# Two-layer hybrid diffusion transformer with AdaLN modulation

A Trainium2 kernel in Tile, and a series of changes to it. Each change is traced through the code, then its result is given.

The kernel runs two layers over 640 tokens (128 context, 512 latent), held feature-major in `xT` as [128, 8, 640]. Each layer projects the normalised input with `w_in`, mixes tokens in groups A, B and C into `m32`, then applies `w_out` and a gated feed-forward part whose 22 hidden blocks of 128 are taken in three slices. The operands of `product` and `product_half` are split into an F32R `hi` and `lo`, and both accumulate hi·hi, hi·lo and lo·hi in PSUM pairs of tag `B`. Beyond those that the prologue's norm uses, the modulation columns `modc` come from generators queued in `later`, advanced by `tick()` inside the products, with `while later:` to drain whatever is left. Buffers are tiles of tagged pools; Tile derives all waits from the access history and gives a tile its slot at its first write.

## The inputs

The reference program's inputs, by name, type and shape:

~~~text
x_prompt: float32 [1, 128, 1024]
x_sample: float32 [1, 512, 1024]
cache_k: float32 [1, 2, 256, 2, 64]
cache_v: float32 [1, 2, 256, 2, 64]
state_gla: float32 [1, 2, 2, 4, 32, 64]
state_delta: float32 [1, 2, 2, 4, 64, 64]
c: float32 [1, 1024]
c_ctx: float32 [1024]
w_mod: float32 [2, 1024, 6144]
b_mod: float32 [2, 6144]
norm_gains: float32 [2, 4, 1024]
w_in: float32 [2, 1024, 2608]
qk_gain: float32 [2, 2, 64]
w_gla_gate: float32 [2, 2, 16, 128]
b_gla_gate: float32 [2, 2, 128]
gla_norm: float32 [2, 64]
conv_w: float32 [2, 5, 768]
a_log: float32 [2, 2, 4]
dt_bias: float32 [2, 2, 4]
delta_norm: float32 [2, 64]
w_out: float32 [2, 1024, 1024]
w_gate: float32 [2, 1024, 2816]
w_up: float32 [2, 1024, 2816]
w_down: float32 [2, 2816, 1024]
~~~

## The kernel

This version passes the check below. Parts that the changes do not touch are left out, as marked.

~~~python
from contextlib import ExitStack
import numpy as np
import concourse.bass as bass
import concourse.tile as tile
from concourse import mybir
from concourse._compat import with_exitstack
F32 = mybir.dt.float32
F32R = mybir.dt.float32r
AF = mybir.ActivationFunctionType
ALU = mybir.AluOpType
AX = mybir.AxisListType
PSUM = bass.MemoryType.PSUM
D = 1024
DEPTH = 2
TCTX, TLAT = 128, 512
T = TCTX + TLAT
NT = T // 128
NCH = T // 64
KD = D // 128
HALF = T // 2
DFF = 2816
NFF = DFF // 128
PW = 2608
EPS = 1e-6
GRID_W = 64
OFF = dict(qa=0, ka=512, va=640, qb=768, kb=896, vb=1024, rb=1280, gcode=1536,
           qc=1568, kc=1824, vc=2080, gc=2336, bcac=2592)
C_ID, C_ONES, C_B64, C_TRI = 0, 128, 256, 384
C_TRIS, C_NEG, C_GM, C_ONE = 640, 768, 896, 960
C_SEL = 964
C_W = 966
# ... lines 32 to 67 left out
def _ap(base, off, dims):
    return bass.AP(base.tensor, base.offset + off, [list(base.ap[0])] + [list(x) for x in dims])
@with_exitstack
def tile_hybrid_dit(ctx: ExitStack, tc: tile.TileContext, I: dict, O: dict):
    nc = tc.nc
    PE, ACT, DVE, POOL, SP = nc.tensor, nc.scalar, nc.vector, nc.gpsimd, nc.sync
    cpool = ctx.enter_context(tc.tile_pool(name="cpool", bufs=1))
    npool = ctx.enter_context(tc.tile_pool(name="npool", bufs=2))
    gpool = ctx.enter_context(tc.tile_pool(name="gpool", bufs=1))
    def g20(i, dt, name):
        return gpool.tile([128, KD, T], dt, tag=f"g{i}", name=name)
# ... lines 79 to 81 left out
    def open_pool(key, name, side):
        st = ExitStack()
        pools[key] = (st, st.enter_context(tc.tile_pool(name=name, bufs=1, side=side, reuse_waits="tile")))
    def close_pool(key):
        pools.pop(key)[0].close()
    def P_(key):
        return pools[key][1]
    aspill = [nc.dram_tensor(f"aspill{l}", (6, 128, T), F32, kind="Internal").ap() for l in range(DEPTH)]
    gspill = [nc.dram_tensor(f"gspill{l}", (4, 128, T), F32, kind="Internal").ap() for l in range(DEPTH)]
    xspill = [nc.dram_tensor(f"xspill{l}", (128, KD, T), F32, kind="Internal").ap() for l in range(DEPTH)]
    psB = ctx.enter_context(tc.tile_pool(name="psB", bufs=2, space=PSUM))
    psS = ctx.enter_context(tc.tile_pool(name="psS", bufs=2, space=PSUM))
    def bigps(name="pb"):
        return psB.tile([128, 2, 512], F32, tag="B", name=name)
    def smallps(name="ps", ring="S"):
        return psS.tile([128, 512], F32, tag=ring, name=name)
    def cps(name):
        return smallps(name, "C")
    cst = cpool.tile([128, C_W], F32, name="cst")
# ... lines 101 to 111 left out
    def keep(i):
        if pinned:
            tc.keep_in_program_order(i)
        return i
    def mm(out, lhsT, rhs, start=True, stop=True):
        keep(PE.matmul(out, lhsT=lhsT, rhs=rhs, start=start, stop=stop))
    def pet(out, in_):
        n = in_.shape[0]
        keep(PE.transpose(out, in_, ident[:n, :n]))
    def tt(out, a, b, op, eng=None):
        (eng or DVE).tensor_tensor(out=out, in0=a, in1=b, op=op)
    def act(out, in_, f, **kw):
        i = keep(ACT.activation(out, in_, f, **kw))
        if f == AF.Silu:
            last_silu[0] = i.ins
        elif f == AF.Exp:
            last_exp[0] = i.ins
        return i
    last_silu, last_exp = [None], [None]
    def exp_ln_tables():
        with tc.issue_after(last_silu[0]):
            return ACT.preload_act_table_set("natural_log_exp_and_others").ins
    def split(hi, lo, src):
        act(hi, src, AF.Copy)
        tt(lo, src, hi.bitcast(F32), ALU.subtract)
    def padd(out, a, b):
        POOL.tensor_tensor(out=out, in0=a, in1=b, op=ALU.add)
    def bcl(ap, n):
        return ap.unsqueeze(len(ap.shape)).to_broadcast(list(ap.shape) + [n])
    def bc1(ap, n):
        return ap.unsqueeze(1).to_broadcast([ap.shape[0], n] + list(ap.shape[1:]))
    def load_cols(rows_list, n, name):
        r = P_("w0").tile([128, 128], F32, tag="rows", name=name + "_r", bufs=4)
        at = 0
        for src, k in rows_list:
            SP.dma_start(out=r[at:at + k, :], in_=src)
            at += k
        ps = smallps()
        pet(ps[:, :n], r[:n, :])
        c = cpool.tile([128, n], F32, name=name)
        DVE.tensor_copy(c, ps[:, :n])
        return c
# ... lines 154 to 156 left out
    WB = [2, 2]
    xT = P_("x").tile([128, KD, T], F32, tag="xT", name="xT")
    open_pool("io", "io_in", "left")
    for i in range(NT):
        xr = P_("io").tile([128, D], F32, tag="xrow", name="xr", bufs=5)
        SP.dma_start(out=xr, in_=I["x_prompt"][0] if i == 0 else I["x_sample"][0, (i - 1) * 128:i * 128, :])
        for g in range(2):
            ps = smallps()
            for k in range(4):
                pet(ps[:, k * 128:(k + 1) * 128], xr[:, (g * 4 + k) * 128:(g * 4 + k + 1) * 128])
            o = xT[:, g * 4:g * 4 + 4, i * 128:(i + 1) * 128]
            src = ps.rearrange("p (k t) -> p k t", t=128)
            if g == 0:
                DVE.tensor_copy(o, src)
            else:
                act(o, src, AF.Copy)
    close_pool("io")
    crow = P_("w0").tile([128, 128], F32, tag="rows", name="crow", bufs=4)
    SP.dma_start(out=crow[0:8, :], in_=I["c_ctx"].rearrange("(k p) -> k p", p=128))
    SP.dma_start(out=crow[8:16, :], in_=I["c"][0].rearrange("(k p) -> k p", p=128))
    csil = P_("w0").tile([128, 128], F32, tag="rows", name="csil", bufs=4)
    act(csil[:16, :], crow[:16, :], AF.Silu)
    ps = smallps()
    pet(ps[:, :16], csil[:16, :])
    cond = cpool.tile([128, KD, 32], F32, name="cond")
    DVE.memset(cond, 0.0)
    DVE.tensor_copy(cond[:, :, 0:2], ps[:, :16].rearrange("p (c k) -> p k c", c=2))
    gains = load_cols([(I["norm_gains"].rearrange("l i (k p) -> (l i k) p", p=128), 64)], 64, "gains")
    bmod = load_cols([(I["b_mod"].rearrange("l (j p) -> (l j) p", p=128), 96)], 96, "bmod")
    modc = [cpool.tile([128, 48, 2], F32, name=f"modc{l}") for l in range(DEPTH)]
    MQ = SP
    regions = []
    def mod_steps(l, nb, ring="S", early=False):
        ps = smallps("pmod", ring)
        wp = P_("w0" if early else "w")
        kn, bufs = (4, 14) if early else (2, 2)
        for kh in range(KD // kn):
            if regions:
                raw = regions[0].rearrange("p (k n) -> p k n", k=kn)
                regions.append(regions.pop(0))
            else:
                raw = wp.tile([128, kn, 256], F32, tag="mraw", name="mraw", bufs=bufs)
            (SP if early else MQ).dma_start(out=raw, in_=I["w_mod"][l, kh * kn * 128:(kh + 1) * kn * 128, nb * 256:(nb + 1) * 256]
                         .rearrange("(k p) n -> p k n", p=128))
            for i in range(kn):
                k = kh * kn + i
                j = k % 4
                mm(ps[32 * j:32 * j + 32, :256], cond[:, k, :], raw[:, i, :], start=(k < 4), stop=(k >= 4))
            if not early:
                yield
        rows = wp.tile([128, 256], F32, tag="mrows", name="mrows", bufs=2 if early else 1)
        act(rows, ps[:, :256], AF.Copy)
        yield
        ps2 = (bigps("pmodt")[:, 0, :4] if early else ps[:, 256:260]).rearrange("p (j r) -> p j r", r=2)
        for j in range(2):
            mm(ps2[:, j, :], rows[:, j * 128:(j + 1) * 128], sel)
        tt(modc[l][:, nb * 2:nb * 2 + 2, :], ps2, bcl(bmod[:, l * 48 + nb * 2:l * 48 + nb * 2 + 2], 2), ALU.add)
    def mod_gemv(chunks, hold):
        for l, c in chunks:
            acc = P_("w").tile([128, 2, 512], F32, tag="macc", name="macc", bufs=2)
            for k in range(KD):
                raw = P_("w").tile([128, 512], F32, tag="mraw", name="mraw", bufs=3)
                SP.dma_start(out=raw, in_=I["w_mod"][l, k * 128:(k + 1) * 128, c * 512:(c + 1) * 512])
                for s in range(2):
                    if k == 0:
                        DVE.tensor_scalar(out=acc[:, s, :], in0=raw, scalar1=cond[:, k, s:s + 1], scalar2=None,
                                          op0=ALU.mult)
                    else:
                        DVE.scalar_tensor_tensor(out=acc[:, s, :], in0=raw, scalar=cond[:, k, s:s + 1],
                                                 in1=acc[:, s, :], op0=ALU.mult, op1=ALU.add)
                if k % 4 < hold:
                    yield
                yield
            ps = smallps("pmod", "C")
            for j in range(4):
                for s in range(2):
                    mm(ps[:, 2 * j + s:2 * j + s + 1], acc[:, s, j * 128:(j + 1) * 128], ones[:, 0:1])
            tt(modc[l][:, c * 4:c * 4 + 4, :], ps[:, :8].rearrange("p (j s) -> p j s", s=2),
               bcl(bmod[:, l * 48 + c * 4:l * 48 + c * 4 + 4], 2), ALU.add)
            yield
    def pair2(ap, p, b):
        return ap[:, 2 * p:2 * p + 2, halves[b]]
    class SumSq:
        def __init__(self):
            self.acc = npool.tile([128, HALF], F32, tag="acc", name="acc")
            self.n = 0
        def add(self, src):
            sq = npool.tile([128, 2, HALF], F32, tag="sq", name="sq", bufs=3)
            act(sq, src, AF.Square)
            self.n += 1
            if self.n == 1:
                padd(self.acc, sq[:, 0, :], sq[:, 1, :])
            elif self.n < 4:
                for i in range(2):
                    padd(self.acc, self.acc, sq[:, i, :])
            else:
                self.last = sq
        def rstd(self):
            ps = smallps("prs")
            for i, a in enumerate((self.acc, self.last[:, 0, :], self.last[:, 1, :])):
                mm(ps[:, :HALF], ones, a, start=(i == 0), stop=(i == 2))
            r = npool.tile([128, HALF], F32, tag="hr", name="rstd", bufs=2)
            act(r, ps[:, :HALF], AF.Ln, scale=1.0 / D, bias=epsc)
            act(r, r, AF.Exp, scale=-0.5)
            return r
    def gain_cols(l, gi, j, plus, ks=slice(0, KD), a=None):
        if a is None:
            a = npool.tile([128, KD, 2], F32, tag=f"acol{int(plus)}", name="acol")
        ak = a[:, ks, :]
        g = bcl(gains[:, (l * 4 + gi) * 8 + ks.start:(l * 4 + gi) * 8 + ks.stop], 2)
        tt(ak, modc[l][:, j * 8 + ks.start:j * 8 + ks.stop, :], g, ALU.mult)
        if plus:
            tt(ak, ak, g, ALU.add)
        return a
    def pre_norm_pair(l, b, x, r, a, shift_j, hh, hl, p, u):
        for i in range(2):
            k = 2 * p + i
            for t0, t1, s in segs[b]:
                c = slice(t0 - b * HALF, t1 - b * HALF)
                t = slice(t0, t1)
                sh = modc[l][:, shift_j * 8 + k, s:s + 1]
                DVE.scalar_tensor_tensor(out=u[:, i, c], in0=x[:, k, t], scalar=a[:, k, s:s + 1],
                                         in1=r[:, c], op0=ALU.mult, op1=ALU.mult)
                act(hh[:, k, t], u[:, i, c], AF.Identity, bias=sh)
                DVE.scalar_tensor_tensor(out=hl[:, k, t], in0=u[:, i, c], scalar=sh,
                                         in1=hh[:, k, t].bitcast(F32), op0=ALU.add, op1=ALU.subtract)
    def pre_norm(l, b, x, acc, a, shift_j, hh, hl, y):
        r = acc.rstd()
        for p in range(KD // 2):
            pre_norm_pair(l, b, x, r, a, shift_j, hh, hl, p, pair2(y, p, b))
    def post_norm(b, x, y, acc, a, nacc):
        r = acc.rstd()
        for p in range(KD // 2):
            u = pair2(y, p, b)
            tt(u, u, bc1(r, 2), ALU.mult)
            for i in range(2):
                k = 2 * p + i
                for t0, t1, s in segs[b]:
                    xs = x[:, k, t0:t1]
                    DVE.scalar_tensor_tensor(out=xs, in0=u[:, i, t0 - b * HALF:t1 - b * HALF], scalar=a[:, k, s:s + 1],
                                             in1=xs, op0=ALU.mult, op1=ALU.add)
            if nacc is not None:
                nacc.add(pair2(x, p, b))
    started = []
    def hot():
        return tc.high_priority() if started else ExitStack()
    def wsplit(raw, K, n):
        with hot():
            hi = P_("w").tile([128, 8, 128], F32R, tag="whi", name="whi", bufs=WB[1])
            lo = P_("w").tile([128, 8, 128], F32R, tag="wlo", name="wlo", bufs=WB[1])
            act(hi[:, :K, :n], raw[:, :K, :n], AF.Copy)
            tt(lo[:, :K, :n], raw[:, :K, :n], hi[:, :K, :n].bitcast(F32), ALU.subtract)
        return hi, lo
    def wload(src, K, name="wraw"):
        with hot():
            raw = P_("w").tile([128, 8, 128], F32, tag="wraw", name=name, bufs=WB[0])
            SP.dma_start(out=raw[:, :K, :], in_=src.rearrange("(k p) n -> p k n", p=128))
        return wsplit(raw, K, 128)
    later = []
    def tick():
        if later and next(later[0], later) is later:
            later.pop()
    def product(w, xh, xl, K, M=128):
        hi, lo = w
        ps = bigps("pmm")
        for W, xs in ((hi, (xh, xl)), (lo, (xh,))):
            for k in range(K):
                if k % (K // 2) == 0:
                    tick()
                for X in xs:
                    for b in range(2):
                        mm(ps[:M, b, :HALF], W[:, k, :M], X[:, k, b * HALF:(b + 1) * HALF],
                           start=(k == 0 and W is hi and X is xh),
                           stop=(k == K - 1 and W is lo))
        return ps
    def product_half(ws, xh, xl, K, b):
        ps = bigps("pmm")
        for i, (hi, lo) in enumerate(ws):
            for W, xs in ((hi, (xh, xl)), (lo, (xh,))):
                for k in range(K):
                    if k == 0:
                        tick()
                    for X in xs:
                        mm(ps[:, i, :HALF], W[:, k, :], X[:, k, halves[b]], start=(k == 0 and W is hi and X is xh),
                           stop=(k == K - 1 and W is lo))
        return ps
    def half2(ap):
        return ap.rearrange("p (b t) -> p b t", b=2)
    def head_rstd(src, inv, name, ring="S"):
        sq = npool.tile([128, T], F32, tag="sq", name="hsq", bufs=3)
        act(sq, src, AF.Square)
        for hs in halves:
            ps = smallps("phn", ring)
            mm(ps[:, :HALF], bones, sq[:, hs])
            r = npool.tile([128, HALF], F32, tag="hr", name=name, bufs=2)
            act(r, ps[:, :HALF], AF.Ln, scale=inv, bias=epsc)
            act(r, r, AF.Exp, scale=-0.5)
            yield hs, r
# ... lines 355 to 362 left out
    with tc.issue_after(exp_ln_tables()):
        r0 = [xacc[b].rstd() for b in range(2)]
        a1 = None
        for at in range(8):
# ... lines 367 to 369 left out
            if at % 2:
                p = at // 2
                a1 = gain_cols(0, 0, 1, True, slice(2 * p, 2 * p + 2), a1)
                u = npool.tile([128, 2, HALF], F32, tag="sq", name="u", bufs=3)
                pre_norm_pair(0, 0, xT, r0[0], a1, 0, hh, hl, p, u)
        pinned.clear()
        for p in range(KD // 2):
            u = npool.tile([128, 2, HALF], F32, tag="sq", name="u", bufs=3)
# ... lines 378 to 380 left out
    hr = P_("w0").tile([128, 128], F32, tag="rows", name="hr", bufs=4)
# ... lines 382 to 388 left out
    hgain = cpool.tile([128, 8], F32, name="hgain")
    DVE.tensor_copy(hgain, hps[:, :8])
    qgain = cpool.tile([128, 2], F32, name="qgain")
    DVE.tensor_scalar(out=qgain, in0=hgain[:, 0:4:2], scalar1=0.125, scalar2=None, op0=ALU.mult)
    alog = cpool.tile([128, 16], F32, name="alog")
    SP.dma_start(out=alog, in_=I["a_log"].rearrange("l d h -> (l d h)").partition_broadcast(128))
    dtb = cpool.tile([128, 2, 8], F32, name="dtb")
    SP.dma_start(out=dtb.rearrange("p l x -> p (l x)"),
                 in_=I["dt_bias"].rearrange("l d h -> (l d h)").partition_broadcast(128))
    nea = cpool.tile([128, 2, 8], F32, name="nea")
# ... lines 399 to 401 left out
    for l in range(DEPTH):
        w = cpool.tile([64, 256], F32, name=f"wgg{l}")
# ... lines 404 to 408 left out
    for l in range(DEPTH):
        SP.dma_start(out=xspill[l], in_=xT)
        if l:
            close_pool("f")
# ... lines 413 to 418 left out
        else:
            close_pool("w0")
        WB[:] = [2, 2]
        open_pool("mix", f"mix{l}", "left")
        mp = P_("mix")
        def p5(tag, name):
            return mp.tile([128, 1280], F32, tag=tag, name=name)
        def t2(name, dt=F32):
            return mp.tile([128, T], dt, tag="t2", name=name, bufs=3)
        def small(shape, tag, bufs=2):
            return mp.tile(shape, F32, tag=tag, name=tag, bufs=bufs)
        open_pool("inv", f"inv{l}", "left")
        def t5(name):
            return P_("inv").tile([128, 1280], F32, tag="t5", name=name, bufs=6)
        if l == 0:
            for i in range(2):
                regions.append(P_("w").tile([128, 512], F32, tag="mraw", name="mraw", bufs=2))
            for d in ("TPT0","TPT1"):
                z = p5(d, "mraws")
                regions += [z[:, 0:512], z[:, 512:1024]]
            later.append(m for nb in range(8, 20) for m in mod_steps(0, nb))
        def proj(col):
            return product(wload(I["w_in"][l, :, col:col + 128], KD), hh, hl, KD)
        def to_token(dst, src, j, ring="S"):
            for i0, n in ((0, 4), (4, 1)):
                pt = smallps("ptok", ring)
                for i in range(n):
                    pet(pt[:, i * 128:(i + 1) * 128], src[:, (i0 + i) * 128:(i0 + i + 1) * 128])
                act(dst[:, i0:i0 + n, j * 128:(j + 1) * 128],
                    pt[:, :n * 128].rearrange("p (i e) -> p i e", e=128), AF.Copy)
        def to_units(dst, src, j):
            for i0, n in ((0, 4), (4, 1)):
                pt = cps("ptok")
                for i in range(n):
                    pet(pt[:, i * 128:(i + 1) * 128], src[:, (i0 + i) * 128:(i0 + i + 1) * 128])
                pv = pt[:, :n * 128].rearrange("p (i e) -> p i e", e=128)
                for p in range(2):
                    for x in range(2):
                        o = dst[64 * x:64 * x + 64, 2 * i0 + p:2 * (i0 + n):2, j, :]
                        v = pv[64 * p:64 * p + 64, :, 64 * x:64 * x + 64]
                        if p == x:
# ... lines 460 to 462 left out
        kq = mp.tile([128, 2560], F32, tag="kq", name="kq").rearrange("p (j c t) -> p j c t", j=2, c=2)
# ... lines 464 to 503 left out
        with tc.high_priority():
            raw = P_("w").tile([128, 8, 128], F32, tag="wraw", name="wsm", bufs=WB[0])
# ... lines 506 to 511 left out
        gsm = mp.tile([128, T], F32, tag="gsm", name="gsm")
# ... lines 513 to 546 left out
        E = [P_("inv").tile([128, 1280], F32, tag=f"E{d}", name="E").rearrange("p (u t) -> p u t", u=20)
# ... lines 548 to 587 left out
        A = E
# ... lines 589 to 611 left out
        for jj in range(31):
            n, m = 31 - jj, jj + 1
            tvs = []
            for d in range(2):
                j = jj if d == 0 else 31 - jj
                r0, c0 = (j + 1, 0) if d == 0 else (0, j)
                tv = P_("inv").tile([128, 256], F32, tag=f"fs{d}", name="fs")[:, :n * m].rearrange("p (a b) -> p a b", a=n)
# ... lines 619 to 622 left out
        TPT = []
        for d in range(2):
            f, g = d, 1 - d
            TD = t5("TD")[:, :1024].rearrange("p (u t) -> p u t", u=32)
# ... lines 627 to 632 left out
            Y = t5("Y")[:, :T].rearrange("p (u s) -> p u s", u=20)
# ... lines 634 to 656 left out
        qb = mp.tile([128, T], F32, tag="qb", name="qb")
        ps = proj(OFF["qb"])
        act(half2(qb), ps[:, :, :HALF], AF.Copy, scale=32.0 ** -0.5)
        kb = mp.tile([128, T], F32, tag="kb", name="kb")
        ps = proj(OFF["kb"])
        act(half2(kb), ps[:, :, :HALF], AF.Copy)
        vtb = p5("vtb", "vtb").rearrange("p (i e) -> p i e", i=NT)
        for j in range(2):
            vb = t2("vb")
            ps = proj(OFF["vb"] + 128 * j)
            act(half2(vb), ps[:, :, :HALF], AF.Copy)
            to_token(vtb, vb, j)
        for j in (4, 5, 0, 1, 2, 3):
            z = t2("za")
            ps = proj(OFF["qa"] + 128 * j)
            act(half2(z), ps[:, :, :HALF], AF.Copy)
            SP.dma_start(out=aspill[l][j], in_=z)
        while later:
            tick()
        regions.clear()
        close_pool("w")
        m32 = g20(0, F32, "m32")
        kv = g20(1, F32, "kv").rearrange("p k t -> p (k t)")
        open_pool("a", f"ap{l}", "right")
        open_pool("b", f"bp{l}", "left")
        bp = P_("b")
        def gated_out(k0, gcol, g0):
            for j in range(2):
                o = m32[:, k0 + j, :]
                gate = t2("gate")
                SP.dma_start(out=gate, in_=gspill[l][g0 + j])
                for hs, r in head_rstd(o, 1.0 / 64.0, "orstd"):
                    DVE.scalar_tensor_tensor(out=o[:, hs], in0=o[:, hs], scalar=gcol, in1=r,
                                             op0=ALU.mult, op1=ALU.mult)
                    tt(o[:, hs], o[:, hs], gate[:, hs], ALU.mult)
        def group_a():
            ap = P_("a")
            ropet = ap.tile([128, 1024], F32, tag="rope", name="rope")
            SP.dma_start(out=ropet, in_=I["rope"])
            cos, sin = ropet[:, 0:512], ropet[:, 512:1024]
            def rope(x):
                xl = x[:, TCTX:T]
                rot = npool.tile([128, T], F32, tag="sq", name="rot", bufs=3)[:, :512]
                DVE.stream_shuffle(out=rot, in_=xl, mask=[(i + 16) % 32 for i in range(32)])
                tt(rot, rot, sin, ALU.mult)
                tt(xl, xl, cos, ALU.mult)
                tt(xl, xl, rot, ALU.add)
            kA, vA = t2("kA"), t2("vA")
            SP.dma_start(out=kA, in_=aspill[l][4])
            SP.dma_start(out=vA, in_=aspill[l][5])
            for hs, r in head_rstd(kA, 1.0 / 64.0, "krstd"):
                DVE.scalar_tensor_tensor(out=kA[:, hs], in0=kA[:, hs], scalar=hgain[:, 2 * l + 1:2 * l + 2], in1=r,
                                         op0=ALU.mult, op1=ALU.mult)
            V = ap.tile([128, 7, 128], F32, tag="V", name="V")
# ... lines 711 to 714 left out
            ko = ap.tile([128, 128], F32, tag="nr", name="ko", bufs=2)
# ... lines 716 to 726 left out
            KH, KL = [], []
# ... lines 728 to 739 left out
            for j in range(4):
# ... lines 741 to 747 left out
                qs = ap.tile([128, 2, T], F32R, tag="qs", name="qs", bufs=2)
# ... lines 749 to 753 left out
                for qt in range(NT):
                    nk, wb, nb = (1, 128, 1) if qt == 0 else (6, 384, 2)
                    kt0 = 0 if qt == 0 else 128
                    rs = ap.tile([128, 2], F32, tag="rs", name="rs", bufs=2)
                    PT, pS = [], []
                    for x in range(2):
# ... lines 760 to 766 left out
                        nm = ap.tile([128, 1], F32, tag="nm", name="nm", bufs=2)
                        DVE.tensor_reduce(out=nm, in_=ps[:, :nb, :wb], axis=AX.XY, op=ALU.max, negate=True)
                        Pm = ap.tile([128, 768], F32, tag="Pm", name="Pm", bufs=2)
                        act(Pm[:, :nk * 128].rearrange("p (b t) -> p b t", b=nb), ps[:, :nb, :wb], AF.Exp,
                            bias=nm, accum_out=rs[:, x:x + 1])
                        pT = ap.tile([128, 6, 128], F32, tag="PT", name="PT", bufs=2)
# ... lines 773 to 784 left out
                    ri = ap.tile([128, 2], F32, tag="ri", name="ri", bufs=2)
# ... lines 786 to 788 left out
                    nr = ap.tile([128, 128], F32, tag="nr", name="nr", bufs=2)
# ... lines 790 to 792 left out
        def decays():
            for d in range(2):
                e = bp.tile([128, 1280], F32, tag=f"eg{d}", name="eg").rearrange("p (j t) -> p j t", j=2)
                for j in range(2):
                    for i0, n in ((0, 4), (4, 1)):
                        ps = cps("peg")
                        for i in range(n):
                            for x in range(2):
                                h = 4 * d + 2 * j + x
                                mm(ps[64 * x:64 * x + 64, i * 128:(i + 1) * 128],
                                   gC[:, i0 + i, h:h + 1].to_broadcast([128, 64]), tri[d])
                        act(e[:, j, i0 * 128:(i0 + n) * 128], ps[:, :n * 128], AF.Exp)
                eg.append(e)
        def group_c():
            oC = m32[:, 6:8, :]
            S = {}
# ... lines 809 to 875 left out
        def group_b():
            def b2(name):
                return bp.tile([128, T], F32, tag="b2", name=name, bufs=6)
            gl = bp.tile([128, 1280], F32, tag="gl", name="gl").rearrange("p (i x) -> p i x", i=NT)
# ... lines 880 to 891 left out
            dg = bp.tile([128, T], F32, tag="dgB", name="dgB").rearrange("p (i h t) -> p i h t", i=NT, h=4)
            SB = bp.tile([128, 1280], F32, tag="SB", name="SB").rearrange("p (d c v) -> p d c v", d=2, c=NCH)
# ... lines 894 to 904 left out
            att = bp.tile([128, 1280], F32, tag="gl", name="attB").rearrange("p (i h t) -> p i h t", i=NT, h=4)
            for d in range(2):
# ... lines 907 to 915 left out
                q = bp.tile([128, T], F32, tag=f"qI{d}", name="qI")
# ... lines 917 to 925 left out
                for seq in orders:
                    for c in (seq if seq is orders[0] else seq[:-1]):
                        P = slice(64 * (c % 2), 64 * (c % 2) + 64)
# ... lines 929 to 982 left out
            for p in range(2):
                for f in range(2):
                    r = slice(p * 64 + 32 * f, p * 64 + 32 * f + 32)
                    act(att[r, :, :, 32 * f:32 * f + 32].rearrange("p i h t -> p (i h) t"),
                        dg[r].rearrange("p i h t -> p (i h) t"), AF.Copy)
            oB = m32[:, 4:6, :]
            for i0, n in ((0, 4), (4, 1)):
                pn = [smallps("pon") for _ in range(2)]
                for h in range(4):
                    half = slice(64 * (h % 2), 64 * (h % 2) + 64)
                    r = slice(32 * h, 32 * h + 32)
                    for c in range(2 * n):
                        z = 2 * i0 + c
                        for d in range(2):
                            mm(pn[h // 2][half, c * 64:(c + 1) * 64], SB[r, d, z, :], qI[d][r, z * 64:(z + 1) * 64],
                               start=(d == 0), stop=(d == 1))
                for j in range(2):
                    act(oB[:, j, i0 * 128:(i0 + n) * 128], pn[j][:, :n * 128], AF.Copy)
                for p in range(2):
                    pi = smallps("poi")
                    P = slice(64 * p, 64 * p + 64)
                    for i in range(n):
                        for h in range(4):
                            half = slice(64 * (h % 2), 64 * (h % 2) + 64)
                            z = (i * 2 + h // 2) * 64
                            mm(pi[half, z:z + 64], vtb[P, i0 + i, 64 * h:64 * h + 64], att[P, i0 + i, h, :])
                    for j in range(2):
                        oj = oB[:, j, i0 * 128:(i0 + n) * 128].rearrange("p (i q t) -> p i q t", q=2, t=64)[:, :, p, :]
                        pj = pi[:, :n * 128].rearrange("p (i j t) -> p i j t", j=2, t=64)[:, :, j, :]
                        tt(oj, pj, oj, ALU.add)
                    yield
        def outs(k0, gain, g0):
            gated_out(k0, hgain[:, gain + l:gain + l + 1], g0)
        eg = []
        A, B, C = group_a(), group_b(), group_c()
        for _ in A:
            pass
        decays()
        for _ in C:
            pass
        for _ in B:
            pass
        outs(4, 4, 0)
        outs(6, 6, 2)
        order.close()
        close_pool("b")
        close_pool("mix")
        close_pool("a")
        open_pool("x", f"xp{l}", "left")
        xT = P_("x").tile([128, KD, T], F32, tag="xT", name="xT")
        SP.dma_start(out=xT, in_=xspill[l])
        open_pool("f", f"ffn{l}", "left")
        open_pool("w", f"wp_ffn{l}", "right")
        open_pool("m", f"yp{l}", "right")
        fp = P_("f")
        def fsplit(name):
            return [fp.tile([128, KD, T], F32R, tag=t, name=name + t) for t in ("fh", "fl")]
        WB[:] = [2, 5 if l + 1 < DEPTH else 6]
        mhh, mhl = fsplit("m")
        for k in range(KD):
            split(mhh[:, k, :], mhl[:, k, :], m32[:, k, :])
        def run_units(units, ahead, load, step, between=None):
            first, last = ahead
            n = len(units)
            seq = []
            for g in ([units[:first]] if first else []) + [[u] for u in units[first:n - last]] + \
                    ([units[n - last:]] if last else []):
                seq += [(u, b) for b in range(2) for u in g]
            W = {}
            for at, (u, b) in enumerate(seq):
                if between is not None and at == len(seq) - last:
                    between()
                if u not in W:
                    W[u] = load(u)
                step(u, b, W[u])
        y = P_("m").tile([128, KD, T], F32, tag="y", name="y")
        acc = [SumSq() for _ in range(2)]
        def w_out_load(p):
            return [wload(I["w_out"][l, :, n * 128:(n + 1) * 128], KD) for n in (2 * p, 2 * p + 1)]
        def w_out_step(p, b, ws):
            ps = product_half(ws, mhh, mhl, KD, b)
            with hot():
                act(pair2(y, p, b), ps[:, :, :HALF], AF.Copy)
                acc[b].add(pair2(y, p, b))
        hh, hl = g20(0, F32R, "hh"), g20(1, F32R, "hl")
        a0, a1 = gain_cols(l, 1, 2, False), gain_cols(l, 2, 4, True)
        def turn(b):
            xacc = SumSq()
            post_norm(b, xT, y, acc[b], a0, xacc)
            pre_norm(l, b, xT, xacc, a1, 3, hh, hl, y)
        run_units(list(range(4)), (0, 3), w_out_load, w_out_step, lambda: turn(0))
        turn(1)
        last_norm = last_exp[0]
        if l + 1 < DEPTH:
            later.append(mod_gemv([(l, 10), (l, 11)] + [(l + 1, c) for c in range(12)], 2))
        y = P_("m").tile([128, KD, T], F32, tag="y", name="yf")
        for f0, f1 in ((0, 8), (8, 16), (16, 22)):
            fh, fl = fsplit("f")
            if f1 == NFF:
                acc = [SumSq() for _ in range(2)]
            def up_load(j):
                return [wload(I[w][l, :, j * 128:(j + 1) * 128], KD) for w in ("w_gate", "w_up")]
            def up_step(j, b, ws):
                ps = product_half(ws, hh, hl, KD, b)
                sg_ = fp.tile([128, HALF], F32, tag="sg", name="sg", bufs=2)
                with tc.issue_after(last_norm):
                    act(sg_, ps[:, 0, :HALF], AF.Silu)
                tt(sg_, ps[:, 1, :HALF], sg_, ALU.mult)
                split(fh[:, j - f0, halves[b]], fl[:, j - f0, halves[b]], sg_)
            def down_load(p):
                return [wload(I["w_down"][l, f0 * 128:f1 * 128, n * 128:(n + 1) * 128], f1 - f0)
                        for n in (2 * p, 2 * p + 1)]
            def down_step(p, b, ws):
                ps = product_half(ws, fh, fl, f1 - f0, b)
                if f0 == 0:
                    act(pair2(y, p, b), ps[:, :, :HALF], AF.Copy)
                else:
                    tt(pair2(y, p, b), ps[:, :, :HALF], pair2(y, p, b), ALU.add)
                if f1 == NFF:
                    acc[b].add(pair2(y, p, b))
            run_units(list(range(f0, f1)), (2 if f0 == 0 else 0, 0), up_load, up_step)
            if f1 < NFF:
                run_units(list(range(4)), (0, 0), down_load, down_step)
        if l + 1 < DEPTH:
            while later:
                tick()
            hh, hl = g20(0, F32R, "hh"), g20(1, F32R, "hl")
            a1 = gain_cols(l + 1, 0, 1, True)
        a0 = gain_cols(l, 3, 5, False)
        tables = ExitStack()
        def turn(b):
            if b == 0:
                tables.enter_context(tc.issue_after(exp_ln_tables()))
            xacc = SumSq() if l + 1 < DEPTH else None
            post_norm(b, xT, y, acc[b], a0, xacc)
            if l + 1 < DEPTH:
                pre_norm(l + 1, b, xT, xacc, a1, 0, hh, hl, y)
        run_units(list(range(4)), (0, 3), down_load, down_step, lambda: turn(0))
        turn(1)
        tables.close()
    close_pool("f")
    close_pool("m")
    close_pool("w")
    open_pool("io", "io_out", "left")
    for i in range(NT):
        xr = P_("io").tile([128, D], F32, tag="xrow", name="yr", bufs=3)
        for g in range(2):
            ps = smallps()
            for k in range(4):
                pet(ps[:, k * 128:(k + 1) * 128], xT[:, g * 4 + k, i * 128:(i + 1) * 128])
            if g == 0:
                DVE.tensor_copy(xr[:, :512], ps)
# ... lines 1135 to 1139 left out
_INS = ["x_prompt", "x_sample", "cache_k", "cache_v", "state_gla", "state_delta", "c", "c_ctx", "w_mod", "b_mod",
        "norm_gains", "w_in", "qk_gain", "w_gla_gate", "b_gla_gate", "gla_norm", "conv_w", "a_log", "dt_bias",
        "delta_norm", "w_out", "w_gate", "w_up", "w_down"]
_OUTS = [("y_prompt", (1, TCTX, D)), ("y_sample", (1, TLAT, D)),
         ("new_cache_k", (1, DEPTH, TCTX, 2, 64)), ("new_cache_v", (1, DEPTH, TCTX, 2, 64)),
         ("new_state_gla", (1, DEPTH, 2, 4, 32, 64)), ("new_state_delta", (1, DEPTH, 2, 4, 64, 64))]
def kernel(**inputs):
# ... lines 1147 to 1152 left out
    for name, a in named.items():
        arrays[f"in_{name}_dram"] = a
        I[name] = nc.dram_tensor(f"in_{name}_dram", a.shape, mybir.dt.from_np(a.dtype), kind="ExternalInput").ap()
    for name, shape in _OUTS:
        O[name] = nc.dram_tensor(f"out_{name}_dram", shape, F32, kind="ExternalOutput").ap()
# ... lines 1158 to 1162 left out
~~~

## The check

Each version is built for the chip and then run in the instruction-level simulator with its race detector on. The run must end, and the outputs must be finite and agree with the reference within bounds. A version can fail by a data race (a PSUM bank conflict among them), a semaphore race, a deadlock, NaN or inf, wrong values, a read of memory that it has not written, or a refusal by the build. The simulator fills memory that was never written with NaN and refuses most reads of bytes that still belong to an earlier tile. Tile gives a tile its slot at its first write; tiles of one tag take their slots in the order in which the code first writes them, while other ready work may be reordered; a deadlock over slots is found when the kernel is built.

## Change 1, to the kernel above

~~~diff
--- before.py
+++ after.py
@@ -1074,7 +1074,7 @@
         turn(1)
         last_norm = last_exp[0]
         if l + 1 < DEPTH:
-            later.append(mod_gemv([(l, 10), (l, 11)] + [(l + 1, c) for c in range(12)], 2))
+            later.append(m for nb in range(24) for m in mod_steps(l + 1, nb, "C"))
         y = P_("m").tile([128, KD, T], F32, tag="y", name="yf")
         for f0, f1 in ((0, 8), (8, 16), (16, 22)):
             fh, fl = fsplit("f")
~~~

For the layers that have a successor, the change replaces the `mod_gemv` generator queued in `later`, which listed chunks of layers `l` and `l + 1`, with `mod_steps(l + 1, nb, "C")` over 24 blocks. Two things are to be checked: whether every column of `modc[l]` that `gain_cols(l, 3, 5, False)` reads has been written, and whether the `mraw` and `mrows` tiles of `mod_steps` fit in pool `w`.

`gain_cols(l, 3, 5, False)` reads `modc[l]` at `j * 8`, columns 40 to 47. Block `nb` of `mod_steps` writes columns `nb * 2` and `nb * 2 + 1`, so the layer-0 queue over `range(8, 20)` covers columns 16 to 39 of `modc[0]`. The prologue's norm uses columns 0 to 15 only. Chunk `c` of the removed list wrote four columns from `c * 4`, so `(l, 10)` and `(l, 11)` were the writers of 40 to 47. The new generator passes `l + 1` to all 24 blocks, so its 48 columns all land in `modc[1]`.

In pool `w`, `regions` is empty after `regions.clear()`, so a block takes two `mraw` slots of 2 KiB and one `mrows` slot of 1 KiB. These 5 KiB replace 14 KiB of `macc` and `mraw`, so the room suffices.

In layer 0 the reads of columns 16 to 39 by `gain_cols(l, 1, 2, False)`, `gain_cols(l, 2, 4, True)` and shift 3 find written data. After `while later:`, the multiply in `gain_cols(l, 3, 5, False)` reads columns of `modc[0]` that no line has written.

Verdict: it reads memory that it has not written, or goes out of bounds.

Result: the version read memory that it had not written, or went out of bounds.

~~~text
RuntimeError: Attempt to read data for sbuf tensor modc0_178 (id: 20) accessed memory that's uninitialized
~~~

## Change 2, to the kernel above

~~~diff
--- before.py
+++ after.py
@@ -185,6 +185,10 @@
     bmod = load_cols([(I["b_mod"].rearrange("l (j p) -> (l j) p", p=128), 96)], 96, "bmod")
     modc = [cpool.tile([128, 48, 2], F32, name=f"modc{l}") for l in range(DEPTH)]
     MQ = SP
+    def w_mod_tiles():
+        for _ in range(2):
+            P_("w").tile([128, 2, 256], F32, tag="mraw", name="mraw", bufs=2)
+        P_("w").tile([128, 256], F32, tag="mrows", name="mrows", bufs=1)
     regions = []
     def mod_steps(l, nb, ring="S", early=False):
         ps = smallps("pmod", ring)
@@ -211,11 +215,15 @@
         for j in range(2):
             mm(ps2[:, j, :], rows[:, j * 128:(j + 1) * 128], sel)
         tt(modc[l][:, nb * 2:nb * 2 + 2, :], ps2, bcl(bmod[:, l * 48 + nb * 2:l * 48 + nb * 2 + 2], 2), ALU.add)
-    def mod_gemv(chunks, hold):
+    def mod_gemv(chunks, hold, z):
+        accs = [z[:, 1024 * i:1024 * i + 1024].rearrange("p (s n) -> p s n", s=2) for i in range(2)]
+        raws = [z[:, 2048 + 512 * i:2560 + 512 * i] for i in range(6)]
         for l, c in chunks:
-            acc = P_("w").tile([128, 2, 512], F32, tag="macc", name="macc", bufs=2)
+            acc = accs[0]
+            accs.append(accs.pop(0))
             for k in range(KD):
-                raw = P_("w").tile([128, 512], F32, tag="mraw", name="mraw", bufs=3)
+                raw = raws[0]
+                raws.append(raws.pop(0))
                 SP.dma_start(out=raw, in_=I["w_mod"][l, k * 128:(k + 1) * 128, c * 512:(c + 1) * 512])
                 for s in range(2):
                     if k == 0:
@@ -245,10 +253,10 @@
             act(sq, src, AF.Square)
             self.n += 1
             if self.n == 1:
-                padd(self.acc, sq[:, 0, :], sq[:, 1, :])
+                tt(self.acc, sq[:, 0, :], sq[:, 1, :], ALU.add)
             elif self.n < 4:
                 for i in range(2):
-                    padd(self.acc, self.acc, sq[:, i, :])
+                    tt(self.acc, self.acc, sq[:, i, :], ALU.add)
             else:
                 self.last = sq
         def rstd(self):
@@ -300,14 +308,13 @@
     started = []
     def hot():
         return tc.high_priority() if started else ExitStack()
-    def wsplit(raw, K, n):
+    def wsplit(raw, K, n, home=None):
         with hot():
-            hi = P_("w").tile([128, 8, 128], F32R, tag="whi", name="whi", bufs=WB[1])
-            lo = P_("w").tile([128, 8, 128], F32R, tag="wlo", name="wlo", bufs=WB[1])
+            hi, lo = home or [P_("w").tile([128, 8, 128], F32R, tag=t, name=t, bufs=WB[1]) for t in ("whi", "wlo")]
             act(hi[:, :K, :n], raw[:, :K, :n], AF.Copy)
             tt(lo[:, :K, :n], raw[:, :K, :n], hi[:, :K, :n].bitcast(F32), ALU.subtract)
         return hi, lo
-    def wload(src, K, name="wraw"):
+    def wload(src, K, name="wraw", home=None):
         with hot():
             raw = P_("w").tile([128, 8, 128], F32, tag="wraw", name=name, bufs=WB[0])
             SP.dma_start(out=raw[:, :K, :], in_=src.rearrange("(k p) n -> p k n", p=128))
@@ -436,7 +443,7 @@
             for d in ("TPT0","TPT1"):
                 z = p5(d, "mraws")
                 regions += [z[:, 0:512], z[:, 512:1024]]
-            later.append(m for nb in range(8, 20) for m in mod_steps(0, nb))
+            later.append(m for nb in range(8, 24) for m in mod_steps(0, nb))
         def proj(col):
             return product(wload(I["w_in"][l, :, col:col + 128], KD), hh, hl, KD)
         def to_token(dst, src, j, ring="S"):
@@ -1035,9 +1042,11 @@
         open_pool("w", f"wp_ffn{l}", "right")
         open_pool("m", f"yp{l}", "right")
         fp = P_("f")
+        if l + 1 < DEPTH:
+            w_mod_tiles()
         def fsplit(name):
             return [fp.tile([128, KD, T], F32R, tag=t, name=name + t) for t in ("fh", "fl")]
-        WB[:] = [2, 5 if l + 1 < DEPTH else 6]
+        WB[:] = [2, 6]
         mhh, mhl = fsplit("m")
         for k in range(KD):
             split(mhh[:, k, :], mhl[:, k, :], m32[:, k, :])
@@ -1074,7 +1083,7 @@
         turn(1)
         last_norm = last_exp[0]
         if l + 1 < DEPTH:
-            later.append(mod_gemv([(l, 10), (l, 11)] + [(l + 1, c) for c in range(12)], 2))
+            later.append(m for nb in range(24) for m in mod_steps(l + 1, nb, "C"))
         y = P_("m").tile([128, KD, T], F32, tag="y", name="yf")
         for f0, f1 in ((0, 8), (8, 16), (16, 22)):
             fh, fl = fsplit("f")
~~~

The change computes modulation with `mod_steps` alone, adds `w_mod_tiles`, moves the `SumSq` additions to `DVE`, gives `wsplit` an optional `home`, and sets `WB` to `[2, 6]`. Two things are to be checked: whether the blocks queued in `later` write all `modc` columns before they are read, and whether pool `w` has room and free slots for `mraw` and `mrows` after `w_mod_tiles`.

In layer 0 `later` receives blocks 8 to 23. Block `nb` writes columns `nb * 2` and `nb * 2 + 1`, hence columns 16 to 47 of `modc[0]`, and all of them are traced by the end of the `while later:` ahead of `regions.clear()`, before the feed-forward part. There `gain_cols` with `j` of 2, 4 and 5 and shift 3 read within 16 to 47. The second queue runs 24 blocks for `l + 1`, all 48 columns of `modc[1]`, and is drained before `gain_cols(l + 1, 0, 1, True)`. Every read follows its writer.

The tiles of `w_mod_tiles` are never written, so they hold no slot; their counts, 2 and 1, are those `mod_steps` passes, and `mod_gemv` is not called. Pool `w` needs 8 KiB for `wraw`, 48 for `whi` and `wlo`, 4 for `mraw` and 1 for `mrows`: 61 KiB, against 62 in the kernel above. An `mraw` slot frees after its two matmuls and `mrows` after the two matmuls with `sel`, neither needing a later block.

`home` stays `None`, and `DVE` forms the same fp32 sums in `SumSq`.

Verdict: it passes the check.

Result: the version passed the check.

## Change 3, on top of change 2

~~~diff
--- before.py
+++ after.py
@@ -185,10 +185,6 @@
     bmod = load_cols([(I["b_mod"].rearrange("l (j p) -> (l j) p", p=128), 96)], 96, "bmod")
     modc = [cpool.tile([128, 48, 2], F32, name=f"modc{l}") for l in range(DEPTH)]
     MQ = SP
-    def w_mod_tiles():
-        for _ in range(2):
-            P_("w").tile([128, 2, 256], F32, tag="mraw", name="mraw", bufs=2)
-        P_("w").tile([128, 256], F32, tag="mrows", name="mrows", bufs=1)
     regions = []
     def mod_steps(l, nb, ring="S", early=False):
         ps = smallps("pmod", ring)
@@ -318,7 +314,11 @@
         with hot():
             raw = P_("w").tile([128, 8, 128], F32, tag="wraw", name=name, bufs=WB[0])
             SP.dma_start(out=raw[:, :K, :], in_=src.rearrange("(k p) n -> p k n", p=128))
-        return wsplit(raw, K, 128)
+        return wsplit(raw, K, 128, home)
+    def spare_homes():
+        z = g20(1, F32R, "wspare").rearrange("p k t -> p (k t)")
+        z = [z[:, 1024 * i:1024 * i + 1024].rearrange("p (k n) -> p k n", n=128) for i in range(4)]
+        return [(z[0], z[1]), (z[2], z[3])]
     later = []
     def tick():
         if later and next(later[0], later) is later:
@@ -443,7 +443,7 @@
             for d in ("TPT0","TPT1"):
                 z = p5(d, "mraws")
                 regions += [z[:, 0:512], z[:, 512:1024]]
-            later.append(m for nb in range(8, 24) for m in mod_steps(0, nb))
+            later.append(m for nb in range(8, 20) for m in mod_steps(0, nb))
         def proj(col):
             return product(wload(I["w_in"][l, :, col:col + 128], KD), hh, hl, KD)
         def to_token(dst, src, j, ring="S"):
@@ -1042,8 +1042,6 @@
         open_pool("w", f"wp_ffn{l}", "right")
         open_pool("m", f"yp{l}", "right")
         fp = P_("f")
-        if l + 1 < DEPTH:
-            w_mod_tiles()
         def fsplit(name):
             return [fp.tile([128, KD, T], F32R, tag=t, name=name + t) for t in ("fh", "fl")]
         WB[:] = [2, 6]
@@ -1056,7 +1054,8 @@
             seq = []
             for g in ([units[:first]] if first else []) + [[u] for u in units[first:n - last]] + \
                     ([units[n - last:]] if last else []):
-                seq += [(u, b) for b in range(2) for u in g]
+                late = g[-1:] + g[:-1] if last and g[-1] == units[-1] else g
+                seq += [(u, 0) for u in g] + [(u, 1) for u in late]
             W = {}
             for at, (u, b) in enumerate(seq):
                 if between is not None and at == len(seq) - last:
@@ -1067,25 +1066,29 @@
         y = P_("m").tile([128, KD, T], F32, tag="y", name="y")
         acc = [SumSq() for _ in range(2)]
         def w_out_load(p):
-            return [wload(I["w_out"][l, :, n * 128:(n + 1) * 128], KD) for n in (2 * p, 2 * p + 1)]
+            return [wload(I["w_out"][l, :, n * 128:(n + 1) * 128], KD, home=spare[n % 2] if p == 3 else None)
+                    for n in (2 * p, 2 * p + 1)]
         def w_out_step(p, b, ws):
             ps = product_half(ws, mhh, mhl, KD, b)
             with hot():
                 act(pair2(y, p, b), ps[:, :, :HALF], AF.Copy)
                 acc[b].add(pair2(y, p, b))
+        spare = spare_homes()
         hh, hl = g20(0, F32R, "hh"), g20(1, F32R, "hl")
         a0, a1 = gain_cols(l, 1, 2, False), gain_cols(l, 2, 4, True)
         def turn(b):
             xacc = SumSq()
             post_norm(b, xT, y, acc[b], a0, xacc)
             pre_norm(l, b, xT, xacc, a1, 3, hh, hl, y)
-        run_units(list(range(4)), (0, 3), w_out_load, w_out_step, lambda: turn(0))
+        run_units(list(range(4)), (0, 4), w_out_load, w_out_step, lambda: turn(0))
         turn(1)
         last_norm = last_exp[0]
         if l + 1 < DEPTH:
-            later.append(m for nb in range(24) for m in mod_steps(l + 1, nb, "C"))
+            SP.dma_start(out=xspill[l + 1], in_=xT)
+            z = P_("x").tile([128, KD, T], F32, tag="xT", name="mgemv").rearrange("p k t -> p (k t)")
+            later.append(mod_gemv([(l, 10), (l, 11)] + [(l + 1, c) for c in range(12)], 2, z))
         y = P_("m").tile([128, KD, T], F32, tag="y", name="yf")
-        for f0, f1 in ((0, 8), (8, 16), (16, 22)):
+        for f0, f1 in ((0, 6), (6, 14), (14, 22)):
             fh, fl = fsplit("f")
             if f1 == NFF:
                 acc = [SumSq() for _ in range(2)]
@@ -1099,25 +1102,31 @@
                 tt(sg_, ps[:, 1, :HALF], sg_, ALU.mult)
                 split(fh[:, j - f0, halves[b]], fl[:, j - f0, halves[b]], sg_)
             def down_load(p):
-                return [wload(I["w_down"][l, f0 * 128:f1 * 128, n * 128:(n + 1) * 128], f1 - f0)
-                        for n in (2 * p, 2 * p + 1)]
+                return [wload(I["w_down"][l, f0 * 128:f1 * 128, n * 128:(n + 1) * 128], f1 - f0,
+                              home=spare[n % 2] if f1 == NFF and p == 3 else None) for n in (2 * p, 2 * p + 1)]
             def down_step(p, b, ws):
                 ps = product_half(ws, fh, fl, f1 - f0, b)
                 if f0 == 0:
                     act(pair2(y, p, b), ps[:, :, :HALF], AF.Copy)
+                elif f1 < NFF:
+                    tt(pair2(y, p, b), ps[:, :, :HALF], pair2(y, p, b), ALU.add)
                 else:
-                    tt(pair2(y, p, b), ps[:, :, :HALF], pair2(y, p, b), ALU.add)
-                if f1 == NFF:
-                    acc[b].add(pair2(y, p, b))
-            run_units(list(range(f0, f1)), (2 if f0 == 0 else 0, 0), up_load, up_step)
+                    with hot():
+                        tt(pair2(y, p, b), ps[:, :, :HALF], pair2(y, p, b), ALU.add)
+                        acc[b].add(pair2(y, p, b))
+            run_units(list(range(f0, f1)), (3 if f0 == 0 else 0, 0), up_load, up_step)
             if f1 < NFF:
                 run_units(list(range(4)), (0, 0), down_load, down_step)
         if l + 1 < DEPTH:
             while later:
                 tick()
-            hh, hl = g20(0, F32R, "hh"), g20(1, F32R, "hl")
+            xT = P_("x").tile([128, KD, T], F32, tag="xT", name="xT")
+            SP.dma_start(out=xT, in_=xspill[l + 1])
             a1 = gain_cols(l + 1, 0, 1, True)
         a0 = gain_cols(l, 3, 5, False)
+        spare = spare_homes()
+        if l + 1 < DEPTH:
+            hh, hl = g20(0, F32R, "hh"), g20(1, F32R, "hl")
         tables = ExitStack()
         def turn(b):
             if b == 0:
@@ -1126,7 +1135,7 @@
             post_norm(b, xT, y, acc[b], a0, xacc)
             if l + 1 < DEPTH:
                 pre_norm(l + 1, b, xT, xacc, a1, 0, hh, hl, y)
-        run_units(list(range(4)), (0, 3), down_load, down_step, lambda: turn(0))
+        run_units(list(range(4)), (0, 4), down_load, down_step, lambda: turn(0))
         turn(1)
         tables.close()
     close_pool("f")
~~~

The change restores `mod_gemv` on `xT`'s slot, spilling `xT` to `xspill[l + 1]`, and runs four-unit tails with unit 3's weights in `spare_homes`. Two things are to be checked: whether unit 3's last reads of `wspare` can finish before `turn(0)` needs `hl` in the same slot, and whether `xT` is reloaded intact after `mgemv` releases its slot.

With `(0, 4)`, `run_units` traces units 0, 1, 2, 3 for half 0, calls `between()`, then traces 3, 0, 1, 2 for half 1. Units 0 to 2 fill the six `whi` and six `wlo` slots; unit 3's four views take 4096 of the 5120 elements of `wspare`, tag `g1`. In `turn(0)` the first write of `hl` waits for step (3, 1). That step reads `mhh`, `mhl` (or `fh`, `fl`) and `wspare`, and needs the `B` slot that (2, 0) gives up when evacuated into `y`. Its matmuls depend on nothing in `turn(0)`, so they issue while `hl` waits.

The spill to `xspill[l + 1]` follows `turn(1)`. `mgemv` shares the single `xT` slot, so its first DMA waits for the spill and the norms. Its two accumulators of 1024 and six buffers of 512 fill exactly 5120 elements. The up and down steps themselves use neither `xT` nor `mgemv`. By the end of `while later:` the last use of `mgemv` is traced; the reload then waits for that slot and for the spilled bytes. The second `turn` looks `xT` up when called and gets the reloaded tile.

Verdict: it passes the check.

Result: the version passed the check.

## Change 4, on top of change 3

~~~diff
--- before.py
+++ after.py
@@ -134,8 +134,6 @@
     def split(hi, lo, src):
         act(hi, src, AF.Copy)
         tt(lo, src, hi.bitcast(F32), ALU.subtract)
-    def padd(out, a, b):
-        POOL.tensor_tensor(out=out, in0=a, in1=b, op=ALU.add)
     def bcl(ap, n):
         return ap.unsqueeze(len(ap.shape)).to_broadcast(list(ap.shape) + [n])
     def bc1(ap, n):
@@ -1066,14 +1064,12 @@
         y = P_("m").tile([128, KD, T], F32, tag="y", name="y")
         acc = [SumSq() for _ in range(2)]
         def w_out_load(p):
-            return [wload(I["w_out"][l, :, n * 128:(n + 1) * 128], KD, home=spare[n % 2] if p == 3 else None)
-                    for n in (2 * p, 2 * p + 1)]
+            return [wload(I["w_out"][l, :, n * 128:(n + 1) * 128], KD) for n in (2 * p, 2 * p + 1)]
         def w_out_step(p, b, ws):
             ps = product_half(ws, mhh, mhl, KD, b)
             with hot():
                 act(pair2(y, p, b), ps[:, :, :HALF], AF.Copy)
                 acc[b].add(pair2(y, p, b))
-        spare = spare_homes()
         hh, hl = g20(0, F32R, "hh"), g20(1, F32R, "hl")
         a0, a1 = gain_cols(l, 1, 2, False), gain_cols(l, 2, 4, True)
         def turn(b):
~~~

The change removes `padd`, and `w_out_load` now takes all its weight tiles from pool `w` instead of placing unit 3's in `spare_homes`. Two things are to be checked: whether the `whi` and `wlo` tiles that `run_units` keeps alive with `(0, 4)` can all get slots under `WB[1]`, and whether `spare` is bound before `down_load` uses it.

`run_units(list(range(4)), (0, 4), ...)` makes one group: steps (0, 0), (1, 0), (2, 0), (3, 0), then `turn(0)`, then (3, 1), (0, 1), (1, 1), (2, 1). A unit loads two matrices, each taking one `whi` and one `wlo`, and `WB[1]` is 6. Units 0 to 2 take all six slots and keep them, because their half-1 steps read the weights again.

Unit 3's first `wload` fills `wraw`, and its `act(hi...)` needs a seventh `whi` slot. The first to free is unit 0's, after the matmuls of (0, 1). Those write a `bigps` tile of tag `B`, first written in code order behind the `B` tiles of (3, 0) and (3, 1). Both of these begin with unit 3's first `hi`, the tile that waits. The circle is closed, and the build finds it. Unit 3's two `wraw` tiles also stay unread, so later loads stall, and `xT` stays held against `mgemv`.

`spare` is only indexed when `f1 == NFF and p == 3`, after the remaining `spare = spare_homes()`, so that place holds. `padd` has no printed caller left.

Verdict: it deadlocks.

Result: the version deadlocked.

~~~text
DeadlockException: Deadlock detected!
Tile wraw_6088 (needed by I-6089, InstDMACopy from kernel.py::314) is waiting for a slot of tag 'wraw' (without tag= or offset=, a tile's tag is its name) of pool 'wp_ffn0' (bufs=2); all of that tag's slots are held by wraw_5646, wraw_5652.
Tile mgemv_6084 (needed by I-6101, InstDMACopy from kernel.py::221) is waiting for a slot of tag 'xT' of pool 'xp0' (bufs=1); all of that tag's slots are held by xT_5410.
Tile whi_5648 (needed by I-5650, InstActivation from kernel.py::124) is waiting for a slot of tag 'whi' (without tag= or offset=, a tile's tag is its name) of pool 'wp_ffn0' (bufs=6); all of that tag's slots are held by whi_5451, whi_5457, whi_5516, whi_5522, whi_5582, whi_5588.
If the tiles on a line above must be live at the same time, raise bufs= for their tag or give some of them another tag.
[cut]
~~~

## Change 5, to the kernel above

~~~diff
--- before.py
+++ after.py
@@ -185,6 +185,10 @@
     bmod = load_cols([(I["b_mod"].rearrange("l (j p) -> (l j) p", p=128), 96)], 96, "bmod")
     modc = [cpool.tile([128, 48, 2], F32, name=f"modc{l}") for l in range(DEPTH)]
     MQ = SP
+    def w_mod_tiles():
+        for _ in range(2):
+            P_("w").tile([128, 2, 256], F32, tag="mraw", name="mraw", bufs=2)
+        P_("w").tile([128, 256], F32, tag="mrows", name="mrows", bufs=1)
     regions = []
     def mod_steps(l, nb, ring="S", early=False):
         ps = smallps("pmod", ring)
@@ -211,29 +215,9 @@
         for j in range(2):
             mm(ps2[:, j, :], rows[:, j * 128:(j + 1) * 128], sel)
         tt(modc[l][:, nb * 2:nb * 2 + 2, :], ps2, bcl(bmod[:, l * 48 + nb * 2:l * 48 + nb * 2 + 2], 2), ALU.add)
-    def mod_gemv(chunks, hold):
-        for l, c in chunks:
-            acc = P_("w").tile([128, 2, 512], F32, tag="macc", name="macc", bufs=2)
-            for k in range(KD):
-                raw = P_("w").tile([128, 512], F32, tag="mraw", name="mraw", bufs=3)
-                SP.dma_start(out=raw, in_=I["w_mod"][l, k * 128:(k + 1) * 128, c * 512:(c + 1) * 512])
-                for s in range(2):
-                    if k == 0:
-                        DVE.tensor_scalar(out=acc[:, s, :], in0=raw, scalar1=cond[:, k, s:s + 1], scalar2=None,
-                                          op0=ALU.mult)
-                    else:
-                        DVE.scalar_tensor_tensor(out=acc[:, s, :], in0=raw, scalar=cond[:, k, s:s + 1],
-                                                 in1=acc[:, s, :], op0=ALU.mult, op1=ALU.add)
-                if k % 4 < hold:
-                    yield
-                yield
-            ps = smallps("pmod", "C")
-            for j in range(4):
-                for s in range(2):
-                    mm(ps[:, 2 * j + s:2 * j + s + 1], acc[:, s, j * 128:(j + 1) * 128], ones[:, 0:1])
-            tt(modc[l][:, c * 4:c * 4 + 4, :], ps[:, :8].rearrange("p (j s) -> p j s", s=2),
-               bcl(bmod[:, l * 48 + c * 4:l * 48 + c * 4 + 4], 2), ALU.add)
-            yield
+    def w_mod_block(l, nb, ring="S"):
+        for _ in mod_steps(l, nb, ring):
+            pass
     def pair2(ap, p, b):
         return ap[:, 2 * p:2 * p + 2, halves[b]]
     class SumSq:
@@ -305,7 +289,7 @@
             hi = P_("w").tile([128, 8, 128], F32R, tag="whi", name="whi", bufs=WB[1])
             lo = P_("w").tile([128, 8, 128], F32R, tag="wlo", name="wlo", bufs=WB[1])
             act(hi[:, :K, :n], raw[:, :K, :n], AF.Copy)
-            tt(lo[:, :K, :n], raw[:, :K, :n], hi[:, :K, :n].bitcast(F32), ALU.subtract)
+            tt(lo[:, :K, :n], raw[:, :K, :n], hi[:, :K, :n].bitcast(F32), ALU.subtract, POOL)
         return hi, lo
     def wload(src, K, name="wraw"):
         with hot():
@@ -436,7 +420,7 @@
             for d in ("TPT0","TPT1"):
                 z = p5(d, "mraws")
                 regions += [z[:, 0:512], z[:, 512:1024]]
-            later.append(m for nb in range(8, 20) for m in mod_steps(0, nb))
+            later.append(m for nb in range(8, 24) for m in mod_steps(0, nb))
         def proj(col):
             return product(wload(I["w_in"][l, :, col:col + 128], KD), hh, hl, KD)
         def to_token(dst, src, j, ring="S"):
@@ -1035,9 +1019,11 @@
         open_pool("w", f"wp_ffn{l}", "right")
         open_pool("m", f"yp{l}", "right")
         fp = P_("f")
+        if l + 1 < DEPTH:
+            w_mod_tiles()
         def fsplit(name):
             return [fp.tile([128, KD, T], F32R, tag=t, name=name + t) for t in ("fh", "fl")]
-        WB[:] = [2, 5 if l + 1 < DEPTH else 6]
+        WB[:] = [2, 6]
         mhh, mhl = fsplit("m")
         for k in range(KD):
             split(mhh[:, k, :], mhl[:, k, :], m32[:, k, :])
@@ -1074,7 +1060,7 @@
         turn(1)
         last_norm = last_exp[0]
         if l + 1 < DEPTH:
-            later.append(mod_gemv([(l, 10), (l, 11)] + [(l + 1, c) for c in range(12)], 2))
+            later.append(m for nb in range(24) for m in mod_steps(l + 1, nb, "C"))
         y = P_("m").tile([128, KD, T], F32, tag="y", name="yf")
         for f0, f1 in ((0, 8), (8, 16), (16, 22)):
             fh, fl = fsplit("f")
~~~

The change replaces `mod_gemv` with `mod_steps` blocks, adds `w_mod_tiles` and `w_mod_block`, sets `WB` to `[2, 6]`, and issues the `lo` subtraction of `wsplit` on `POOL`. Two things are to be checked: whether the `POOL` subtraction gives `lo` the right values before the matmuls read it, and whether the blocks queued in `later` write every `modc` column before its reader.

`tt` takes the engine as its fifth argument, so the subtraction of `wsplit` runs on `POOL`. Its operands `raw`, `hi.bitcast(F32)` and `lo` are tiles of pool `w` in SBUF with the same `[:, :K, :n]` index. The Trainium skill, "GPSIMD Engine Reference", states that this engine cannot reach PSUM and that in elementwise work each core serves its own 16 partitions; no operand is in PSUM and none crosses partitions. `ACT` writes `hi`, `POOL` reads it and writes `lo`, and the matmuls read `lo`; Tile orders each pair from these accesses. The subtraction is still `raw - hi`, computed in fp32.

Block `nb` writes columns `nb * 2` and `nb * 2 + 1`. Blocks 8 to 23 give columns 16 to 47 of `modc[0]`, all traced by the end of the `while later:` ahead of `regions.clear()`; the feed-forward part reads gains 2, 4 and 5 and shift 3 from these. The 24 blocks of `l + 1` give all of `modc[1]`, drained before `gain_cols(l + 1, 0, 1, True)`. Pool `w` needs 61 KiB with `WB` at `[2, 6]`, against 62 in the kernel above. `w_mod_block` is never called.

Verdict: it passes the check.

Result: the version passed the check.

## Change 6, to the kernel above

~~~diff
--- before.py
+++ after.py
@@ -185,6 +185,10 @@
     bmod = load_cols([(I["b_mod"].rearrange("l (j p) -> (l j) p", p=128), 96)], 96, "bmod")
     modc = [cpool.tile([128, 48, 2], F32, name=f"modc{l}") for l in range(DEPTH)]
     MQ = SP
+    def w_mod_tiles():
+        for _ in range(2):
+            P_("w").tile([128, 2, 256], F32, tag="mraw", name="mraw", bufs=2)
+        P_("w").tile([128, 256], F32, tag="mrows", name="mrows", bufs=1)
     regions = []
     def mod_steps(l, nb, ring="S", early=False):
         ps = smallps("pmod", ring)
@@ -305,7 +309,7 @@
             hi = P_("w").tile([128, 8, 128], F32R, tag="whi", name="whi", bufs=WB[1])
             lo = P_("w").tile([128, 8, 128], F32R, tag="wlo", name="wlo", bufs=WB[1])
             act(hi[:, :K, :n], raw[:, :K, :n], AF.Copy)
-            tt(lo[:, :K, :n], raw[:, :K, :n], hi[:, :K, :n].bitcast(F32), ALU.subtract)
+            tt(lo[:, :K, :n], raw[:, :K, :n], hi[:, :K, :n].bitcast(F32), ALU.subtract, POOL)
         return hi, lo
     def wload(src, K, name="wraw"):
         with hot():
@@ -436,7 +440,7 @@
             for d in ("TPT0","TPT1"):
                 z = p5(d, "mraws")
                 regions += [z[:, 0:512], z[:, 512:1024]]
-            later.append(m for nb in range(8, 20) for m in mod_steps(0, nb))
+            later.append(m for nb in range(8, 24) for m in mod_steps(0, nb))
         def proj(col):
             return product(wload(I["w_in"][l, :, col:col + 128], KD), hh, hl, KD)
         def to_token(dst, src, j, ring="S"):
@@ -1035,9 +1039,11 @@
         open_pool("w", f"wp_ffn{l}", "right")
         open_pool("m", f"yp{l}", "right")
         fp = P_("f")
+        if l + 1 < DEPTH:
+            w_mod_tiles()
         def fsplit(name):
             return [fp.tile([128, KD, T], F32R, tag=t, name=name + t) for t in ("fh", "fl")]
-        WB[:] = [2, 5 if l + 1 < DEPTH else 6]
+        WB[:] = [2, 6]
         mhh, mhl = fsplit("m")
         for k in range(KD):
             split(mhh[:, k, :], mhl[:, k, :], m32[:, k, :])
@@ -1074,7 +1080,7 @@
         turn(1)
         last_norm = last_exp[0]
         if l + 1 < DEPTH:
-            later.append(mod_gemv([(l, 10), (l, 11)] + [(l + 1, c) for c in range(12)], 2))
+            later.append(m for nb in range(24) for m in mod_steps(l + 1, nb, "C"))
         y = P_("m").tile([128, KD, T], F32, tag="y", name="yf")
         for f0, f1 in ((0, 8), (8, 16), (16, 22)):
             fh, fl = fsplit("f")
~~~

The change queues `mod_steps` blocks in place of `mod_gemv`, which stays defined, adds `w_mod_tiles`, sets `WB` to `[2, 6]`, and moves the `lo` subtraction of `wsplit` to `POOL`. Two things are to be checked: whether `modc[0]` is fully written by blocks 8 to 23 and the earlier ones before use, and whether `POOL` can write `lo` correctly without blocking the slots of `whi` and `wlo`.

The layer-0 queue now runs `range(8, 24)`, and each block writes two columns from `nb * 2`, so `modc[0]` gets columns 16 to 47. The prologue's norm needs gain 1 and shift 0, columns 0 to 15, and precedes this queue. After `while later:` it is empty, before the feed-forward part reads columns 16 to 23, 24 to 31, 32 to 39 and, through `gain_cols(l, 3, 5, False)`, 40 to 47. The second queue fills all 48 columns of `modc[1]` before `gain_cols(l + 1, 0, 1, True)`. `mod_gemv` is defined but never called, so every `mraw` tile of this pool has `bufs=2`, in agreement with `w_mod_tiles`.

The `POOL` subtraction reads `raw` and `hi` and writes `lo`, all SBUF tiles with equal indices, elementwise in fp32. It needs the load, `ACT`'s write of `hi` and a `wlo` slot. `(0, 3)` keeps units 1 to 3 alive together: two matrices each, six `whi` and six `wlo`, exactly `WB[1]`. Each `wraw` slot frees once `ACT` and `POOL` have read it, and each `whi` and `wlo` slot after its unit's half-1 matmuls, so no subtraction holds a slot that it awaits.

Verdict: it passes the check.

Result: the version passed the check.
